# A change to a kernel

A Trainium2 kernel in Tile. Each change is traced through the code before it is run; then its result is given, and at the end why.

## The inputs

From the reference program:

~~~python
D_MODEL = 1024
BATCH = 1
SEQ = 256
DEPTH = 2
GRID_W = 64
MEM_LEN = 256
HEAD_DIM = 64
Q_BLOCK = 128
ROPE_THETA = 10000.0
LN_EPS = 1e-5
RMS_EPS = 1e-6
NA_HEADS = 4
NA_ROWS = 8
NA_COLS = 16
GQA_HEADS = 8
GQA_KV_HEADS = 2
GQA_GROUP = GQA_HEADS // GQA_KV_HEADS
MLA_HEADS = 4
MLA_Q_RANK = 256
MLA_KV_RANK = 128
MLA_NOPE = 64
MLA_ROPE = 32
MLA_V = 64
N_BRANCH = 3
A_WIDTH = NA_HEADS * HEAD_DIM
B_WIDTH = GQA_HEADS * HEAD_DIM
C_WIDTH = MLA_HEADS * MLA_V
IN_SPLITS = (A_WIDTH, A_WIDTH, A_WIDTH,
             B_WIDTH, GQA_KV_HEADS * HEAD_DIM, GQA_KV_HEADS * HEAD_DIM,
             MLA_Q_RANK, MLA_KV_RANK, MLA_ROPE,
             N_BRANCH * D_MODEL)
IN_COLS = sum(IN_SPLITS)
MEM_HEADS = 4
MEM_HEAD_DIM = D_MODEL // MEM_HEADS
D_FF = ((8 * D_MODEL // 3 + 127) // 128) * 128
N_EXPERTS = 8
TOP_K = 2
N_DENSE = (DEPTH + 1) // 2
N_MOE = DEPTH // 2
ALPHA = (2 * DEPTH) ** 0.25
BETA = (8 * DEPTH) ** -0.25
ATT_HEADS = D_MODEL // HEAD_DIM
MAX_REACH = 2048
def setup_inputs(seed=0):
    out = dict(first_inputs(seed))
    for name, value in second_inputs(seed + 1).items():
        if name != "x":
            out[name + "_2"] = value
    return out
def setup_inputs(seed=0):
    import zlib
    import numpy as np
    out = dict(_drawn_inputs(seed))
    spreads = {}
    factors = {'na_rpb': 2.83,
     'gqa_q_norm': 8.0,
     'gqa_k_norm': 8.0,
     'mla_q_norm': 4.377,
     'mla_kv_norm': 3.814,
     'ssm_a_re_2': 200.0,
     'ssm_glu_b_2': 8.0,
     'ssm_a_im_2': 30.76,
     'ssm_log_dt_2': 34.648,
     'ssm_b_re_2': 42.792,
     'ssm_b_im_2': 42.856,
     'ssm_c_re_2': 43.44,
     'ssm_c_im_2': 42.568}
    for name, (base, spread) in spreads.items():
        noise = np.random.default_rng([zlib.crc32(name.encode()), seed]).standard_normal(out[name].shape)
        drawn = base * np.exp(spread * noise) if base else spread * noise
        out[name] = jnp.asarray(drawn.astype(out[name].dtype))
    for name, factor in factors.items():
        out[name] = (out[name] * factor).astype(out[name].dtype)
    return out
~~~

## The kernel

This version passes the check below. Parts that the changes do not touch are left out, as marked.

~~~python
import math
from contextlib import ExitStack, contextmanager
import numpy as np
import concourse.bass as bass
import concourse.tile as tile
from concourse import mybir
from concourse.bass import ds, ts
F32 = mybir.dt.float32
F32R = mybir.dt.float32r
I32 = mybir.dt.int32
AF = mybir.ActivationFunctionType
ALU = mybir.AluOpType
AX = mybir.AxisListType
PSUM = bass.MemoryType.PSUM
P = 128
T = 256
D = 1024
DEPTH = 2
ALPHA = (2 * DEPTH) ** 0.25
LN_EPS = 1e-5
RMS_EPS = 1e-6
D_FF = 2816
# ... lines 23 to 28 stand in the diff
C_PRE = 118
C_PSC = 134
# ... lines 31 to 34 left out
        self.at = [(x, k) for x in xs for k in range(x[0].shape[1])]
# ... lines 36 to 43 left out
class Net:
    def __init__(self, ctx, tc, I):
        self.tc, self.nc, self.I = tc, tc.nc, I
        nc = self.nc
        E = ctx.enter_context
        self.const = E(tc.tile_pool(name="const", bufs=1))
        self.raw = E(tc.tile_pool(name="raw", bufs=RAW))
        self.wh = E(tc.tile_pool(name="wh", bufs=WHL))
        self.wl = E(tc.tile_pool(name="wl", bufs=WHL))
# ... lines 53 to 60 stand in the diff
            nc.sync.dma_start(t, I[n])
            self.cst[n] = t
        self.ident = self.cst["ident"]
        self.pp = self.cst["pp"]
    @contextmanager
    def phase(self, name):
        with self.tc.tile_pool(name=name, bufs=1, reuse_waits="tile") as p:
# ... lines 68 to 75 stand in the diff
        t = self.keep.tile([P, n], F32, tag=tag, name=tag, bufs=bufs)
        src = bass.AP(tensor=row.tensor, offset=row.offset, ap=[[0, P], [1, n]])
# ... lines 78 to 100 stand in the diff
        for a in range(0, kb, step):
            b = min(kb, a + step)
            nc.scalar.copy(H[:, a:b], raw[:, a:b])
            nc.vector.tensor_tensor(L[:, a:b], raw[:, a:b], H[:, a:b].bitcast(F32), op=ALU.subtract)
        return H, L
    def split(self, src, H, L, scale=None):
        nc = self.nc
        if scale is None:
            nc.scalar.copy(H, src)
            nc.vector.tensor_tensor(L, src, H.bitcast(F32), op=ALU.subtract)
        else:
            nc.scalar.activation(H, src, AF.Copy, scale=scale)
            nc.vector.scalar_tensor_tensor(L, src, scale, H.bitcast(F32), op0=ALU.mult, op1=ALU.subtract)
    def mm3(self, ps, sH, sL, mH, mL, first, last, skip=False):
        mm = self.nc.tensor.matmul
        mm(ps, sH, mH, start=first, stop=False, skip_group_check=skip)
        mm(ps, sL, mH, start=False, stop=False, skip_group_check=skip)
        mm(ps, sH, mL, start=False, stop=last, skip_group_check=skip)
    def xT(self, kb, tag, bufs=1):
        pool = self.act
        if tag == "x":
            pool, bufs = self.keep, 2
# ... lines 123 to 145 stand in the diff
    def feat_mm(self, x, w, c0, outs, name="w", bank=False):
        n = len(outs) - 1
        kb = w.shape[0] // P
        for a in range(0, kb, 4):
            b = min(kb, a + 4)
            H, L = self.wtile(w[a * P:b * P, c0:c0 + P * len(outs)], name)
# ... lines 152 to 155 left out
    def transpose_to(self, src, x, k0, half, nblk, gcol=None, bcol=None, scale=None):
        nc = self.nc
        xH, xL = x
# ... lines 159 to 179 left out
    def layer_norm(self, r, idx, half, x):
        nc, v = self.nc, self.nc.vector
        st = self.sm.tile([P, 2, 6], F32, tag="ln_st", name="ln_st")
        mv = self.sm.tile([P, 2], F32, tag="ln_mv", name="ln_mv")
        rs = self.sm.tile([P, 1], F32, tag="ln_rs", name="ln_rs")
        nb = self.sm.tile([P, 1], F32, tag="ln_nb", name="ln_nb")
        for c in range(2):
            v.bn_stats(st[:, c], r[:, ts(c, 512)])
# ... lines 188 to 195 stand in the diff
        v = self.nc.vector
        for c in range(2):
            sl = ts(c, 512)
# ... lines 199 to 206 stand in the diff
        return [self.keep.tile([P, D], F32, tag=f"h{t}", name=f"h{t}", bufs=1) for t in range(2)]
    def embed(self):
        nc = self.nc
        self.h = self.new_h()
        x = self.xT(8, "x")
        rs = [self.rtile(), self.rtile()]
        for t in range(2):
            nc.sync.dma_start(rs[t], self.I["x"][ts(t, P), :])
            self.layer_norm(rs[t], 0, t, x)
        self.affine(rs, 0, self.h)
        return x
    def residual(self, x, w, idx, scale=1.0):
        r = [self.rtile(), self.rtile()]
        def evac(c):
            def f(t, ps):
                self.nc.vector.scalar_tensor_tensor(r[t][:, ts(c, 512)], self.h[t][:, ts(c, 512)], ALPHA, ps,
# ... lines 223 to 247 stand in the diff
            src, scale = pr, 1.0
        v.tensor_reduce(mx, src, axis=AX.X, op=ALU.max)
        v.tensor_scalar(ng, mx, -scale, None, op0=ALU.mult)
        for i in range(2):
            nc.scalar.activation(pr[:, i], src[:, i], AF.Exp, scale=scale, bias=ng[:, i:i + 1],
# ... lines 253 to 259 stand in the diff
        pT = self.act.tile([P, 2, T], F32, tag="pT", name="pT", bufs=4)
        tp = self.tps()
        for t in range(2):
            for kb in range(t + 1 if causal else 2):
                nc.tensor.transpose(tp[:, kb * T + t * P:kb * T + t * P + P], pr[:, t, ts(kb, P)], self.ident)
        if causal:
            nc.scalar.copy(pT[:, 0], tp[:, :T])
            nc.scalar.copy(pT[:, 1, P:], tp[:, T + P:])
        else:
# ... lines 269 to 275 stand in the diff
            mm(o, vs[i][0], pTs[i][:, 0], start=True, stop=False, skip_group_check=True)
            if causal:
                mm(o[:, P:], vs[i][1], pTs[i][:, 1, P:], start=False, stop=True, skip_group_check=True)
            else:
                mm(o, vs[i][1], pTs[i][:, 1], start=False, stop=True, skip_group_check=True)
        return ps[:, :T]
    def rope(self, dst, src, cos, sin, half, tmp):
        v = self.nc.vector
        n = src.shape[1]
        c = cos.unsqueeze(1).to_broadcast([P, n, half])
        s = sin.unsqueeze(1).to_broadcast([P, n, half])
        a, b = src[:, :, :half], src[:, :, half:]
        t1, t2 = tmp[:, 0], tmp[:, 1]
        v.tensor_tensor(t1, a, s, op=ALU.mult)
        v.tensor_tensor(t2, b, s, op=ALU.mult)
        v.tensor_tensor(dst[:, :, :half], a, c, op=ALU.mult)
        v.tensor_tensor(dst[:, :, half:], b, c, op=ALU.mult)
        v.tensor_tensor(dst[:, :, :half], dst[:, :, :half], t2, op=ALU.subtract)
        v.tensor_tensor(dst[:, :, half:], dst[:, :, half:], t1, op=ALU.add)
# ... lines 295 to 299 left out
    def hybrid(self, x, l):
        nc, v, act = self.nc, self.nc.vector, self.act
        I = self.I
# ... lines 303 to 312 left out
        qkT = act.tile([P, 4, T], F32, tag="naqk", name="naqk")
        self.lin_feat(x, w, 0, 512, lambda b, ps: nc.scalar.copy(qkT[:, b], ps), name="wna")
        z = [act.tile([P, 1440], F32, tag=f"z{t}", name=f"z{t}") for t in range(2)]
        def ev(c0, n):
            def f(t, ps):
                if n > 256:
                    nc.scalar.copy(z[t][:, c0:c0 + n // 2], ps[:, :n // 2])
                    nc.vector.tensor_copy(z[t][:, c0 + n // 2:c0 + n], ps[:, n // 2:])
# ... lines 321 to 339 stand in the diff
            return [f[t][:, h * 64:h * 64 + 64] for t in range(2)]
        za = [z[t][:, 0:256] for t in range(2)]
        zv = [z[t][:, 896:1024] for t in range(2)]
        na = [[(qkT[64 * i:64 * i + 64, b], qkT[64 * i:64 * i + 64, 2 + b], hv(za, 2 * b + i)) for i in range(2)]
# ... lines 344 to 346 left out
        kb = act.tile([P, T], F32, tag="kb", name="kb")
# ... lines 348 to 398 left out
        for t in range(2):
# ... lines 400 to 404 left out
            for src, dst in ((qc[t], qcT), (kc[t], kcT)):
                tp = self.tps()
                for h in range(4):
                    nc.tensor.transpose(tp[:96, ts(h, P)], src[:, h], self.ident)
                nc.scalar.copy(dst[:, :, ts(t, P)], tp[:96].rearrange("p (b q) -> p b q", q=P))
# ... lines 410 to 467 stand in the diff
        nc, act = self.nc, self.act
# ... lines 469 to 475 stand in the diff
                s = self.sm.tile([P, T], F32, tag="sil", name="sil", bufs=2)
                nc.scalar.activation(s, ps[:, :T], AF.Silu)
                nc.vector.tensor_tensor(s, s, ps[:, T:], op=ALU.mult)
                self.split(s, hid[0][:, 2 * c + j], hid[1][:, 2 * c + j])
        return self.residual(hid, self.I["ffn_w_down"][0], 3 + 3 * l)
    def route(self, x):
        nc, v, act = self.nc, self.nc.vector, self.act
        I = self.I
        rr = act.tile([P, 8, NE], F32, tag="rtr", name="rtr")
        nc.sync.dma_start(rr, I["moe_router"][0].rearrange("(k p) e -> p k e", p=P))
        H = act.tile([P, 8, NE], F32R, tag="rth", name="rth")
        L = act.tile([P, 8, NE], F32R, tag="rtl", name="rtl")
        self.split(rr, H, L)
        ps = self.mmps("lg")
# ... lines 490 to 499 left out
        mx = [small(f"rmx{i}", [P, 2]) for i in range(2)]
# ... lines 501 to 513 left out
        v.tensor_tensor(d, mx[1], mx[0], op=ALU.subtract)
# ... lines 515 to 518 left out
        self.gate = small("rgate")
        self.mask = small("rmask")
        v.tensor_tensor(self.gate, oh[0], b3(d), op=ALU.mult)
        v.tensor_tensor(eq, oh[1], b3(e), op=ALU.mult)
        v.tensor_tensor(self.gate, self.gate, eq, op=ALU.add)
        v.tensor_tensor(self.mask, oh[0], oh[1], op=ALU.add)
        ps = self.mmps("pos")
        mm = nc.tensor.matmul
        up, on = self.cst["upper"], self.cst["ones"]
# ... lines 528 to 540 left out
        I = self.I
        mm = nc.tensor.matmul
# ... lines 543 to 546 left out
        sl = self.cst["iota128"]
# ... lines 548 to 566 left out
    def expert(self, e, xg, pt, acc):
        nc, v, act = self.nc, self.nc.vector, self.act
        mm = nc.tensor.matmul
        wgu, wd = self.I["moe_w_gu"][0, e], self.I["moe_w_down"][0, e]
        tp = self.tps("pT")
# ... lines 572 to 577 left out
        nc.scalar.copy(ps_, tp[:, :256].rearrange("p (t s) -> p t s", s=P))
        gs = self.sm.tile([P, 1], F32, tag="gslot", name="gslot", bufs=2)
        v.tensor_copy(gs, tp[:, 256:257])
# ... lines 581 to 587 stand in the diff
                    for k in range(2):
                        self.mm3(ps[:, :n], xg[0][:, a + k], xg[1][:, a + k], H[:, k], L[:, k],
# ... lines 590 to 592 left out
            v.tensor_tensor(s[:, :n], s[:, :n], pg[:, :n], op=ALU.mult)
            tp = self.tps("eT")
            nb = n // P
            for k in range(nb):
# ... lines 597 to 603 stand in the diff
                H, L = self.wtile(wd[a * P:b * P, ts(c, 512)], "wd")
                for k in range(a, b):
                    self.mm3(py[c], hid[0][:, k], hid[1][:, k], H[:, k - a], L[:, k - a], k == 0, k == 21)
        for c in range(2):
            yh = act.tile([P, 512], F32R, tag="yh", name="yh")
# ... lines 609 to 619 stand in the diff
            self.cst[n] = act.tile(list(a.shape), F32, name=n)
            nc.sync.dma_start(self.cst[n], a)
        self.route(x)
        hs = [self.keep.tile([P, 2, D], F32R, tag="x" + q, name="hs" + q, bufs=2) for q in "hl"]
        self.hs = [[a[:, t] for t in range(2)] for a in hs]
        acc = self.h
# ... lines 626 to 637 stand in the diff
    def pre_norm(self, l):
        nc, v = self.nc, self.nc.vector
        x = self.xT(8, "x")
        for t in range(2):
            r = self.rtile()
            ss = self.sm.tile([P, 1], F32, tag="pn_s", name="pn_s")
            rs = self.sm.tile([P, 1], F32, tag="pn_r", name="pn_r")
# ... lines 645 to 650 left out
    def post_norm(self, x, w, l, out=None):
        nc, v = self.nc, self.nc.vector
        gg = [self.bcast(self.I["post_norm_2"][l, ts(c, 512)], 512, n) for c, n in enumerate(("lngt", "lnbt"))]
        ps = {}
        for c in range(2):
            def ev(t, p, c=c):
                ps[t, c] = p
            self.lin_tok(x, w, 512 * c, 512, ev, name="wpo")
        for t in range(2):
            s = self.rtile()
            ss = self.sm.tile([P, 2], F32, tag="po_s", name="po_s")
            rs = self.sm.tile([P, 1], F32, tag="po_r", name="po_r")
# ... lines 663 to 666 left out
            for c in range(2):
                sl = ts(c, 512)
# ... lines 669 to 695 left out
    def ssm_prepare(self):
        nc, v, act = self.nc, self.nc.vector, self.act
        I = self.I
        S = [P, 16]
        rot = self.rotp
# ... lines 701 to 745 left out
        re, im, ct, t1 = small("ss_re"), small("ss_im"), small("ss_ct"), small("ss_t1")
        v.scalar_tensor_tensor(im, sn, 2.0, cs, op0=ALU.mult, op1=ALU.mult)
        v.scalar_tensor_tensor(ct, sn, -2.0, sn, op0=ALU.mult, op1=ALU.mult)
        v.scalar_tensor_tensor(re, ct, 1.0, em, op0=ALU.add, op1=ALU.mult)
# ... lines 750 to 765 left out
        for p0 in range(0, 16, 8):
# ... lines 767 to 773 left out
            c0, c1 = self.cmat[:, 0, q8], self.cmat[:, 1, q8]
            tt(c0, cm[0], krb, ALU.mult)
            tt(t5, cm[1], kib, ALU.mult)
            tt(c0, c0, t5, ALU.subtract)
            tt(t5, cm[0], kib, ALU.mult)
            tt(c1, cm[1], krb, ALU.mult)
            v.scalar_tensor_tensor(c1, c1, -1.0, t5, op0=ALU.mult, op1=ALU.subtract)
# ... lines 781 to 787 stand in the diff
            phb, plb = (a[:, q4:q4 + 2].unsqueeze(2).to_broadcast(B) for a in (ph, pl))
# ... lines 789 to 795 left out
            for j, off in ((1, 0.0), (0, 0.25)):
# ... lines 797 to 799 left out
                tt(g, f, g, ALU.subtract)
                v.tensor_scalar(g, g, 0.4999999, -0.4999999, op0=ALU.min, op1=ALU.max)
                nc.scalar.activation(self.rot[:, j, q4:q4 + 2], g, AF.Sin, scale=2 * math.pi)
        self.nsin = rot.tile([P, 16], F32, name="nsin")
# ... lines 804 to 818 stand in the diff
                c = self.rot[:, 0, p, :HT].unsqueeze(1).to_broadcast(B)
                s = self.rot[:, 1, p, :HT].unsqueeze(1).to_broadcast(B)
                m1, m2, z = (act.tile([P, 2, T], F32, tag=n, name=n, bufs=b)
                             for n, b in (("sm1", 5), ("sm2", 2), ("smz", 2)))
                bq, q1, q2, qz = (a.rearrange("p (j t) -> p j t", t=HT) for a in
# ... lines 824 to 831 stand in the diff
                    if h:
                        ini = self.sm.tile([P, 2], F32, tag="sini", name="sini")
                        e = h * HT - 1
                        v.tensor_scalar(ini, z[:, :, e], self.rot[:, 0, p, HT:HT + 1], None, op0=ALU.mult)
# ... lines 836 to 840 left out
                    for j in range(2):
                        v.tensor_tensor_scan(z[:, j, ts(h, HT)], r, m1[:, j, ts(h, HT)], init[j],
# ... lines 843 to 858 stand in the diff
        self.nc.vector.scalar_tensor_tensor(dst, s, 1.0, ps, op0=ALU.add, op1=ALU.mult)
    def even(self, x):
        nc, v, act = self.nc, self.nc.vector, self.act
        I = self.I
        w = I["even_w_in_2"][0]
        re = self.load_tok("rope_e", pool=act)
# ... lines 865 to 913 stand in the diff
            v.tensor_tensor(t2, t2, y, op=ALU.mult)
            nc.scalar.activation(t2, t2, AF.Tanh, scale=math.sqrt(2 / math.pi))
            v.scalar_tensor_tensor(y, t2, 1.0, y, op0=ALU.add, op1=ALU.mult)
            gx = self.xT(4, "sgx")
# ... lines 918 to 920 left out
            def glu(b, ps):
                s = self.sm.tile([P, T], F32, tag="sil", name="sil", bufs=2)
                nc.scalar.activation(s, ps, AF.Tanh, scale=0.5, bias=hb[:, b:b + 1])
                v.scalar_tensor_tensor(s, s, 1.0, y[:, b], op0=ALU.add, op1=ALU.mult)
# ... lines 925 to 930 stand in the diff
        I = self.I
# ... lines 932 to 948 left out
            m = self.sm.tile([P, T], F32, tag="sil", name="pmx", bufs=2)
# ... lines 950 to 953 left out
        self.lin_feat(x, w, 0, 2048, pool, name="wou")
        gs = act.tile([P, 16, T], F32, tag="ogs", name="ogs")
        self.lin_feat(x, w, 2048, 2048, lambda b, ps: self.silu2(gs[:, b], ps), name="wog")
        yx = self.xT(16, "oy")
        for g in range(4):
            def ev(b, ps, g=g):
                b = 4 * g + b
                s = self.sm.tile([P, T], F32, tag="sil", name="sil", bufs=2)
                v.scalar_tensor_tensor(s, ps, self.pp[:, C_PSC + b:C_PSC + b + 1], gs[:, b],
                                       op0=ALU.mult, op1=ALU.mult)
                self.split(s, yx[0][:, b], yx[1][:, b], 0.5)
            self.lin_feat((mixed[0][:, 4 * g:4 * g + 4], mixed[1][:, 4 * g:4 * g + 4]), I["pool_w_2"][0, g], 0, 512,
# ... lines 966 to 981 stand in the diff
            with self.phase("even"):
                self.even(self.pre_norm(0))
        with self.phase("odd"):
# ... lines 985 to 991 left out
    I = {n: a[n] for n in (
        "w_in", "gqa_q_norm", "gqa_k_norm", "mla_w_uq", "mla_w_ukv", "w_proj_a", "w_proj_b", "w_proj_c", "w_out",
        "mem_wq", "mem_wkv", "mem_wo", "ffn_w_gu", "ffn_w_down", "moe_router", "moe_w_gu", "moe_w_down",
        "post_norm_2", "even_w_in_2", "even_w_out_2", "ssm_glu_w_2", "odd_w_in_2", "pool_w_2", "odd_w_out_2")}
# ... lines 996 to 1008 left out
    c0 = np.clip(c - 8, 0, 48)
# ... lines 1010 to 1038 left out
    mult = (dl <= 128).astype(int) + (dl % 4 == 0) + (dl % 16 == 0)
    mult = np.where(dl >= 0, mult, 0)
# ... lines 1041 to 1056 left out
    arrays, I = {}, {}
    for n, v in layout(inputs).items():
        arrays[f"in_{n}_dram"] = v
        I[n] = nc.dram_tensor(f"in_{n}_dram", v.shape, mybir.dt.from_np(v.dtype), kind="ExternalInput").ap()
# ... lines 1061 to 1065 left out
~~~

## The check

Each version is built for the chip and then run in the instruction-level simulator with its race detector on. The run must end, and the outputs must be finite and agree with the reference within bounds. A version can fail by a data race, a semaphore race, a deadlock, NaN or inf, wrong values, a read of memory that it has not written, or a refusal by the build. The simulator fills memory that was never written with NaN and refuses most reads of bytes that still belong to an earlier tile. Tile gives a tile its slot at its first write; tiles of one tag take their slots in the order in which the code first writes them, while other ready work may be reordered; a deadlock over slots is found when the kernel is built.

## Change 1, to the kernel above

~~~diff
--- before.py
+++ after.py
@@ -23,6 +23,12 @@
 NE = 8
 NEG = -1e30
 RAW, WHL = 6, 4
+def AFF(nc):
+    return nc.vector
+def SSE(nc):
+    return nc.gpsimd
+def NRM(nc):
+    return nc.gpsimd
 HT = 128
 C_LNG, C_LNB = 0, 56
 C_MQ, C_MKV = 112, 116
@@ -53,8 +59,9 @@
         self.keep = E(tc.tile_pool(name="keep", bufs=1))
         self.act = None
         self.sm = E(tc.tile_pool(name="sm", bufs=2))
-        self.pm = E(tc.tile_pool(name="pm", bufs=5, space=PSUM))
-        self.pt = E(tc.tile_pool(name="pt", bufs=3, space=PSUM))
+        self.pm = E(tc.tile_pool(name="pm", bufs=3, space=PSUM))
+        self.pt = E(tc.tile_pool(name="pt", bufs=2, space=PSUM))
+        self.ready = {}
         self.cst = {}
         for n in ("ident", "pp"):
             t = self.const.tile(list(I[n].shape), F32, name=n)
@@ -68,8 +75,8 @@
             old, self.act = self.act, p
             yield p
             self.act = old
-    def mmps(self, name="ps"):
-        return self.pm.tile([P, 512], F32, tag="ps", name=name)
+    def mmps(self, name="ps", tag="ps"):
+        return self.pm.tile([P, 512], F32, tag=tag, name=name)
     def tps(self, name="tp"):
         return self.pt.tile([P, 512], F32, tag="tp", name=name)
     def bcast(self, row, n, tag, bufs=1):
@@ -78,23 +85,32 @@
         self.nc.sync.dma_start(t, src)
         return t
     def rsqrt(self, out, var, n, eps, scale=1.0):
-        nc, v = self.nc, self.nc.vector
+        v = self.nc.vector
         ve = self.sm.tile([P, n], F32, tag="rs_v", name="rs_v", bufs=3)
         t = self.sm.tile([P, n], F32, tag="rs_t", name="rs_t", bufs=3)
         v.tensor_scalar(ve, var, scale, eps, op0=ALU.mult, op1=ALU.add)
         v.tensor_scalar(t.bitcast(I32), ve.bitcast(I32), 1, None, op0=ALU.arith_shift_right)
         v.tensor_scalar(out.bitcast(I32), t.bitcast(I32), -1, 0x5F375A86, op0=ALU.mult, op1=ALU.add)
+        v.tensor_scalar(ve, ve, -0.5, None, op0=ALU.mult)
         for _ in range(3):
-            v.tensor_tensor(t, out, out, op=ALU.mult)
-            v.tensor_tensor(t, t, ve, op=ALU.mult)
-            v.tensor_scalar(t, t, -0.5, 1.5, op0=ALU.mult, op1=ALU.add)
-            v.tensor_tensor(out, out, t, op=ALU.mult)
+            if n == 1:
+                v.scalar_tensor_tensor(t, out, out, ve, op0=ALU.mult, op1=ALU.mult)
+            else:
+                v.tensor_tensor(t, out, out, op=ALU.mult)
+                v.tensor_tensor(t, t, ve, op=ALU.mult)
+            v.scalar_tensor_tensor(out, t, 1.5, out, op0=ALU.add, op1=ALU.mult)
+    def fetch(self, src, name="w"):
+        k, n = src.shape
+        raw = self.raw.tile([P, k // P, n], F32, tag="raw", name=f"{name}_r")
+        self.nc.sync.dma_start(raw, src.rearrange("(k p) c -> p k c", p=P))
+        return raw
     def wtile(self, src, name="w"):
         nc = self.nc
         k, n = src.shape
         kb = k // P
-        raw = self.raw.tile([P, kb, n], F32, tag="raw", name=f"{name}_r")
-        nc.sync.dma_start(raw, src.rearrange("(k p) c -> p k c", p=P))
+        raw = self.ready.pop((src.tensor.name, src.offset), None)
+        if raw is None:
+            raw = self.fetch(src, name)
         H = self.wh.tile([P, kb, n], F32R, tag="wh", name=f"{name}_h")
         L = self.wl.tile([P, kb, n], F32R, tag="wl", name=f"{name}_l")
         step = max(1, 1024 // n)
@@ -123,23 +139,33 @@
         H = pool.tile([P, kb, T], F32R, tag=tag + "h", name=tag + "h", bufs=bufs)
         L = pool.tile([P, kb, T], F32R, tag=tag + "l", name=tag + "l", bufs=bufs)
         return H, L
-    def lin_tok(self, x, w, c0, n, evac, halves=(0, 1), name="w"):
+    def lin_tok(self, x, w, c0, n, evac, name="w", tag="ps", lag=False):
         xH, xL = x[0], x[1]
         kb = w.shape[0] // P
-        step = 2
-        ps = {h: self.mmps() for h in halves}
-        for a in range(0, kb, step):
-            b = min(kb, a + step)
-            H, L = self.wtile(w[a * P:b * P, c0:c0 + n], name)
-            for h in halves:
-                for k in range(a, b):
-                    self.mm3(ps[h][:, :n], xH[:, k, ts(h, P)], xL[:, k, ts(h, P)], H[:, k - a], L[:, k - a],
-                             k == 0, k == kb - 1)
-        for h in halves:
+        steps = list(range(0, kb, 2))
+        ps = [self.mmps(tag=tag) for _ in range(2)]
+        tail = steps[-WHL:] if lag else []
+        late = []
+        def go(h, a, H, L):
+            for k in range(a, min(kb, a + 2)):
+                self.mm3(ps[h][:, :n], xH[:, k, ts(h, P)], xL[:, k, ts(h, P)], H[:, k - a], L[:, k - a],
+                         k == 0, k == kb - 1)
+        for a in steps:
+            H, L = self.wtile(w[a * P:min(kb, a + 2) * P, c0:c0 + n], name)
+            go(0, a, H, L)
+            if a in tail:
+                late.append((1, a, H, L))
+            else:
+                go(1, a, H, L)
+        if lag:
+            evac(0, ps[0][:, :n])
+        for q in late:
+            go(*q)
+        for h in range(1 if lag else 0, 2):
             evac(h, ps[h][:, :n])
-    def lin_feat(self, x, w, c0, n, evac, name="w"):
+    def lin_feat(self, x, w, c0, n, evac, name="w", tag="ps"):
         for c in range(0, n, 2 * P):
-            ps = self.mmps()
+            ps = self.mmps(tag=tag)
             self.feat_mm(x, w, c0 + c, [ps[:, ts(i, T)] for i in range(2)], name, bank=True)
             for i in range(2):
                 evac(c // P + i, ps[:, ts(i, T)])
@@ -188,8 +214,8 @@
         v.bn_aggr(mv, st.rearrange("p a b -> p (a b)"))
         self.rsqrt(rs, mv[:, 1:2], 1, LN_EPS)
         v.scalar_tensor_tensor(nb, mv[:, 0:1], -1.0, rs, op0=ALU.mult, op1=ALU.mult)
-        for c in range(2):
-            nc.scalar.activation(r[:, ts(c, 512)], r[:, ts(c, 512)], AF.Identity, scale=rs, bias=nb)
+        nc.scalar.activation(r[:, :512], r[:, :512], AF.Identity, scale=rs, bias=nb)
+        v.tensor_scalar(r[:, 512:], r[:, 512:], rs, nb, op0=ALU.mult, op1=ALU.add)
         if x is not None:
             self.transpose_to(r, x, 0, half, 8, gcol=C_LNG + 8 * idx, bcol=C_LNB + 8 * idx)
     def affine(self, rs, idx, hs):
@@ -199,8 +225,8 @@
             g = self.bcast(self.I["lng"][idx, sl], 512, "lngt")
             b = self.bcast(self.I["lnb"][idx, sl], 512, "lnbt")
             for r, h in zip(rs, hs):
-                v.tensor_tensor(h[:, sl], r[:, sl], g, op=ALU.mult)
-                v.tensor_tensor(h[:, sl], h[:, sl], b, op=ALU.add)
+                AFF(self.nc).tensor_tensor(h[:, sl], r[:, sl], g, op=ALU.mult)
+                AFF(self.nc).tensor_tensor(h[:, sl], h[:, sl], b, op=ALU.add)
     def rtile(self):
         return self.keep.tile([P, D], F32, tag="rt", name="rt", bufs=2)
     def new_h(self):
@@ -223,25 +249,26 @@
                                                     op0=ALU.mult, op1=ALU.add)
             return f
         for c in range(2):
-            self.lin_tok(x, w, c * 512, 512, evac(c), name="wres")
+            self.lin_tok(x, w, c * 512, 512, evac(c), name="wres", lag=(c == 1))
         xo = self.xT(8, "x")
         for t in range(2):
             self.layer_norm(r[t], idx, t, xo)
         self.affine(r, idx, self.h)
         return xo
     def att_scores(self, q, k):
-        ps = self.mmps("sc")
+        ps = self.mmps("sc", "sc")
         n = len(q)
         for t in range(2):
             for j in range(n):
                 self.nc.tensor.matmul(ps[:, ts(t, T)], q[j][:, ts(t, P)], k[j], start=(j == 0), stop=(j == n - 1))
         return ps
-    def att_probs(self, ps, scale, bias=None):
+    def att_probs(self, ps, scale, bias=None, pr=None):
         nc, v = self.nc, self.nc.vector
-        pr = self.act.tile([P, 2, T], F32, tag="pr", name="pr", bufs=2)
-        mx = self.sm.tile([P, 2], F32, tag="mx", name="mx", bufs=3)
-        ng = self.sm.tile([P, 2], F32, tag="ng", name="ng", bufs=3)
-        sm = self.sm.tile([P, 2], F32, tag="sm", name="sm", bufs=3)
+        if pr is None:
+            pr = self.act.tile([P, 2, T], F32, tag="pr", name="pr", bufs=4)
+        mx = self.sm.tile([P, 2], F32, tag="mx", name="mx", bufs=4)
+        ng = self.sm.tile([P, 2], F32, tag="ng", name="ng", bufs=4)
+        sm = self.sm.tile([P, 2], F32, tag="sm", name="sm", bufs=4)
         src = ps.rearrange("p (i k) -> p i k", k=T)
         if bias is not None:
             v.scalar_tensor_tensor(pr, src, scale, bias, op0=ALU.mult, op1=ALU.add)
@@ -253,7 +280,7 @@
                                  accum_out=sm[:, i:i + 1])
         v.reciprocal(sm, sm)
         for i in range(2):
-            v.tensor_scalar(pr[:, i], pr[:, i], sm[:, i:i + 1], None, op0=ALU.mult)
+            NRM(nc).tensor_scalar(pr[:, i], pr[:, i], sm[:, i:i + 1], None, op0=ALU.mult)
         return pr
     def att_pT(self, pr, causal=False):
         nc = self.nc
@@ -269,7 +296,7 @@
             nc.scalar.copy(pT, tp.rearrange("p (k q) -> p k q", q=T))
         return pT
     def att_pv(self, vs, pTs, causal=False):
-        ps = self.mmps("pv")
+        ps = self.mmps("pv", "sc")
         mm = self.nc.tensor.matmul
         for i in range(2):
             o = ps[64 * i:64 * i + 64, :T]
@@ -321,19 +348,19 @@
                 else:
                     nc.scalar.copy(z[t][:, c0:c0 + n], ps)
             return f
+        self.lin_tok(x, w, 512, 512, ev(0, 512), name="wb")
         self.lin_tok(x, w, 1024, 512, ev(512, 512), name="wb")
-        self.lin_tok(x, w, 512, 512, ev(0, 512), name="wb")
         self.lin_tok(x, w, 1536, 416, ev(1024, 416), name="wc")
-        yT = self.xT(8, "y")
+        yT = self.xT(8, "x")
         def attend(pairs, y0, scale, bias=None):
             for b, hs in enumerate(pairs):
                 pTs = []
                 for i, (q, k, _) in enumerate(hs):
-                    bt = None
+                    pr = None
                     if bias is not None:
-                        bt = act.tile([P, 2, T], F32, tag="nab", name="nab", bufs=2)
-                        nc.sync.dma_start(bt, bias[2 * b + i].rearrange("(t q) k -> q t k", q=P))
-                    pTs.append(self.att_pT(self.att_probs(self.att_scores([q], [k]), scale, bt)))
+                        pr = act.tile([P, 2, T], F32, tag="pr", name="nab", bufs=4)
+                        nc.sync.dma_start(pr, bias[2 * b + i].rearrange("(t q) k -> q t k", q=P))
+                    pTs.append(self.att_pT(self.att_probs(self.att_scores([q], [k]), scale, pr, pr)))
                 o = self.att_pv([vv for _, _, vv in hs], pTs)
                 self.split(o, yT[0][:, y0 + b], yT[1][:, y0 + b])
         def hv(f, h):
@@ -410,58 +437,70 @@
         ml = [[(qcT[:, 2 * b + i], kcT[:, 2 * b + i], [vc[t][:, 2 * b + i] for t in range(2)]) for i in range(2)]
               for b in range(2)]
         attend(ml, 6, 96 ** -0.5)
-        gt = {}
-        def gates(c):
-            for br in range(3):
-                for t in range(2):
-                    gt[br, c, t] = act.tile([P, 512], F32, tag=f"gt{t}", name=f"gt{t}", bufs=3)
-                self.lin_tok(x, w, 1952 + 1024 * br + 512 * c, 512,
-                             lambda t, ps, c=c, br=br: nc.scalar.activation(gt[br, c, t], ps, AF.Tanh, scale=0.5),
-                             name="wg")
-        mg = [self.rtile(), self.rtile()]
-        mx = self.xT(8, "x")
-        for c in range(2):
-            gates(c)
-            for br, (nm, k0, kn) in enumerate((("w_proj_a", 0, 2), ("w_proj_b", 2, 4), ("w_proj_c", 6, 2))):
-                def ev_p(t, ps, br=br, c=c):
-                    g = gt[br, c, t]
-                    if br == 0:
-                        v.scalar_tensor_tensor(mg[t][:, ts(c, 512)], g, 1.0, ps, op0=ALU.add, op1=ALU.mult)
-                    else:
-                        v.scalar_tensor_tensor(g, g, 1.0, ps, op0=ALU.add, op1=ALU.mult)
-                        v.tensor_tensor(mg[t][:, ts(c, 512)], mg[t][:, ts(c, 512)], g, op=ALU.add)
-                self.lin_tok((yT[0][:, k0:k0 + kn], yT[1][:, k0:k0 + kn]), I[nm][l], 512 * c, 512, ev_p, name="wp")
+        gt, mg, mx = {}, [], []
+        def gates(br, c):
             for t in range(2):
-                self.transpose_to(mg[t][:, ts(c, 512)], mx, 4 * c, t, 4, scale=0.5)
+                gt[br, c, t] = act.tile([P, 512], F32, tag=f"gt{t}", name=f"gt{t}", bufs=3)
+            self.lin_tok(x, w, 1952 + 1024 * br + 512 * c, 512,
+                         lambda t, ps: nc.scalar.activation(gt[br, c, t], ps, AF.Tanh, scale=0.5), name="wg")
+        def project(br, nm, k0, kn, c):
+            def ev_p(t, ps):
+                g, m = gt[br, c, t], mg[t][:, ts(c, 512)]
+                if br == 0:
+                    v.scalar_tensor_tensor(m, g, 1.0, ps, op0=ALU.add, op1=ALU.mult)
+                else:
+                    v.scalar_tensor_tensor(g, g, 1.0, ps, op0=ALU.add, op1=ALU.mult)
+                    v.tensor_tensor(m, m, g, op=ALU.add)
+            self.lin_tok((yT[0][:, k0:k0 + kn], yT[1][:, k0:k0 + kn]), I[nm][l], 512 * c, 512, ev_p, name="wp", tag="sc")
+        for br, (nm, k0, kn) in enumerate((("w_proj_a", 0, 2), ("w_proj_b", 2, 4), ("w_proj_c", 6, 2))):
+            gates(br, 0)
+            gates(br, 1)
+            if not mg:
+                mg.extend((self.rtile(), self.rtile()))
+            if br == 2:
+                mx = self.xT(8, "x")
+            for c in range(2):
+                project(br, nm, k0, kn, c)
+                if br == 2:
+                    for t in range(2):
+                        self.transpose_to(mg[t][:, ts(c, 512)], mx, 4 * c, t, 4, scale=0.5)
         return self.residual(mx, I["w_out"][l], 1 + 3 * l)
-    def memory_kv(self, l):
-        nc, act = self.nc, self.act
-        memx = self.xT(8, "mem")
-        for t in range(2):
-            m = self.rtile()
-            nc.sync.dma_start(m, self.I["mem"][ts(t, P), :])
-            self.transpose_to(m, memx, 0, t, 8)
-        w = self.I["mem_wkv"][l]
-        self.kmT = act.tile([P, 8, T], F32, tag="kmT", name="kmT")
-        self.vm = act.tile([P, 2, D], F32, tag="vm", name="vm")
-        self.lin_feat(memx, w, 0, D, lambda b, ps: nc.scalar.copy(self.kmT[:, b], ps), name="wmk")
-        for c in range(2):
-            self.lin_tok(memx, w, D + 512 * c, 512,
-                         lambda t, ps, c=c: nc.scalar.copy(self.vm[:, t, ts(c, 512)], ps), name="wmv")
-    def memory_attention(self, x, l):
+    def mem_x(self, tag):
+        x = self.xT(8, tag)
+        m = self.act.tile([P, 2, D], F32, tag="mraw", name="mraw")
+        self.nc.sync.dma_start(m, self.I["mem"].rearrange("(t p) c -> p t c", p=P))
+        for t in range(2):
+            self.transpose_to(m[:, t], x, 0, t, 8)
+        return x
+    def memory_k(self, l, memx, part):
+        if part == 0:
+            self.kmT = self.kvp.tile([P, 8, T], F32, tag="kmT", name="kmT")
+        k = self.kmT
+        self.lin_feat(memx, self.I["mem_wkv"][l], 256 * part, 256,
+                      lambda b, ps: self.nc.scalar.copy(k[:, 2 * part + b], ps), name="wmk")
+    def memory_v(self, l, memx, c):
+        if c == 0:
+            self.vm = self.kvp.tile([P, 2, D], F32, tag="vm", name="vm")
+        vm = self.vm
+        self.lin_tok(memx, self.I["mem_wkv"][l], D + 512 * c, 512,
+                     lambda t, ps: self.nc.scalar.copy(vm[:, t, ts(c, 512)], ps), name="wmv")
+    def memory_attention(self, x, l, memx):
         nc, act = self.nc, self.act
         I = self.I
+        self.memory_v(l, memx, 0)
         qT = act.tile([P, 8, T], F32, tag="qmT", name="qmT")
         self.lin_feat(x, I["mem_wq"][l], 0, D, lambda b, ps: nc.scalar.copy(qT[:, b], ps), name="wmq")
-        yT = self.xT(8, "y")
+        yT = self.xT(8, "x")
+        pTs = [self.att_pT(self.att_probs(self.att_scores([qT[:, 2 * h + j] for j in range(2)],
+                                                          [self.kmT[:, 2 * h + j] for j in range(2)]), 1.0 / 16))
+               for h in range(4)]
+        self.memory_v(l, memx, 1)
         for h in range(4):
-            pT = self.att_pT(self.att_probs(self.att_scores([qT[:, 2 * h + j] for j in range(2)],
-                                                            [self.kmT[:, 2 * h + j] for j in range(2)]), 1.0 / 16))
-            ps = self.mmps("pv")
+            ps = self.mmps("pv", "sc")
             for j in range(2):
                 for kb in range(2):
                     nc.tensor.matmul(ps[:, ts(j, T)], self.vm[:, kb, h * 256 + j * P:h * 256 + j * P + P],
-                                     pT[:, kb], start=(kb == 0), stop=(kb == 1))
+                                     pTs[h][:, kb], start=(kb == 0), stop=(kb == 1))
             self.split(ps.rearrange("p (j q) -> p j q", q=T), yT[0][:, 2 * h:2 * h + 2], yT[1][:, 2 * h:2 * h + 2])
         return self.residual(yT, I["mem_wo"][l], 2 + 3 * l)
     def ffn(self, x, l):
@@ -469,7 +508,7 @@
         w = self.I["ffn_w_gu"][0]
         hid = self.xT(22, "hid")
         for c in range(11):
-            pss = [self.mmps("gu"), self.mmps("gu")]
+            pss = [self.mmps("gu"), self.mmps("gu", "sc")]
             for i in range(2):
                 self.feat_mm(x, w, D_FF * i + 256 * c, [ps[:, ts(i, T)] for ps in pss], "wgu")
             for j, ps in enumerate(pss):
@@ -581,7 +620,7 @@
         hid = [act.tile([P, 22, P], F32R, tag=f"eh{q}", name=f"eh{q}") for q in "hl"]
         for c in range(6):
             n = min(512, D_FF - 512 * c)
-            pa, pg = self.mmps("ea"), self.mmps("eg")
+            pa, pg = self.mmps("ea"), self.mmps("eg", "sc")
             for ps, c0 in ((pa, 512 * c), (pg, D_FF + 512 * c)):
                 for a in range(0, 8, 2):
                     H, L = self.wtile(wgu[a * P:(a + 2) * P, c0:c0 + n], "we")
@@ -597,7 +636,7 @@
                 nc.tensor.transpose(tp[:, ts(k, P)], s[:, ts(k, P)], self.ident)
             self.split(tp[:, :n].rearrange("p (k t) -> p k t", t=P), hid[0][:, 4 * c:4 * c + nb],
                        hid[1][:, 4 * c:4 * c + nb])
-        py = [self.mmps("ey"), self.mmps("ey")]
+        py = [self.mmps("ey"), self.mmps("ey", "sc")]
         for a in range(0, 22, 2):
             b = min(22, a + 2)
             for c in range(2):
@@ -609,11 +648,11 @@
             yl = act.tile([P, 512], F32R, tag="yl", name="yl")
             self.split(py[c], yh, yl, gs)
             for t in range(2):
-                o = self.mmps("eo")
+                o = self.mmps("eo", "sc")
                 mm(o, ps_[:, t], yh, start=True, stop=False)
                 mm(o, ps_[:, t], yl, start=False, stop=True)
                 v.tensor_tensor(acc[t][:, ts(c, 512)], acc[t][:, ts(c, 512)], o, op=ALU.add)
-    def moe(self, x, l, between=None):
+    def moe(self, x, l, between):
         nc, v, act = self.nc, self.nc.vector, self.act
         for n in ("iota8", "iota128", "upper", "ones"):
             a = self.I[n]
@@ -626,12 +665,19 @@
         for t in range(2):
             self.split(self.h[t], self.hs[0][t], self.hs[1][t])
             v.tensor_scalar(self.h[t], self.h[t], ALPHA, None, op0=ALU.mult)
-        self.experts(acc, 0)
-        if between is not None:
-            between()
+        wgu = self.I["moe_w_gu"][0, 0]
+        early = self.rotp.tile([P, 4, 2, 512], F32, tag="rot", name="early")
+        for i in range(4):
+            src = wgu[2 * i * P:(2 * i + 2) * P, :512]
+            nc.sync.dma_start(early[:, i], src.rearrange("(k p) c -> p k c", p=P))
+            self.ready[src.tensor.name, src.offset] = early[:, i]
+        kept, self.ready = self.ready, {}
         n = nc.values_load(self.cmax[0:1, 0:1], min_val=0, max_val=T)
         with self.tc.If(n > P):
             self.experts(acc, P)
+        self.ready = kept
+        self.experts(acc, 0)
+        between()
         for t in range(2):
             self.layer_norm(acc[t], 3 + 3 * l, t, None)
         self.affine(acc, 3 + 3 * l, acc)
@@ -781,7 +827,7 @@
         W = HT + 1
         iot = act.tile([P, W], F32, tag="ssio", name="ssio")
         nc.sync.dma_start(iot, I["iota256"][:, :W])
-        self.rot = rot.tile([P, 2, 16, W], F32, name="rot")
+        self.rot = rot.tile([P, 2, 16, W], F32, tag="rot", name="rot")
         for q4 in range(0, 16, 2):
             B = [P, 2, W]
             it = iot.unsqueeze(1).to_broadcast(B)
@@ -804,15 +850,16 @@
         v.tensor_scalar(self.nsin, self.rot[:, 1, :, HT], -1.0, None, op0=ALU.mult)
     def ssm(self, u):
         nc, v, act = self.nc, self.nc.vector, self.act
-        mm = nc.tensor.matmul
+        mm, g = nc.tensor.matmul, SSE(nc)
         NH = T // HT
         B = [P, 2 * NH, HT]
+        zs = []
         for po in range(4):
-            zs = []
+            del zs[:]
             for pq in range(4):
                 p = 4 * po + pq
                 rows = slice(32 * pq, 32 * pq + 32)
-                ps = self.mmps("bu")
+                ps = self.mmps("bu", "sc")
                 for j in range(2):
                     mm(ps[:, ts(j, T)], self.bmat[rows, po, j], u[rows, po], start=True, stop=True,
                        tile_position=(32 * pq, 0))
@@ -824,8 +871,8 @@
                                   (ps, *(a.rearrange("p j t -> p (j t)") for a in (m1, m2, z))))
                 v.tensor_tensor(q1, bq, c, op=ALU.mult)
                 v.tensor_tensor(q2, bq, s, op=ALU.mult)
-                v.tensor_tensor(m1[:, 0], m1[:, 0], m2[:, 1], op=ALU.add)
-                v.tensor_tensor(m1[:, 1], m1[:, 1], m2[:, 0], op=ALU.subtract)
+                g.tensor_tensor(m1[:, 0], m1[:, 0], m2[:, 1], op=ALU.add)
+                g.tensor_tensor(m1[:, 1], m1[:, 1], m2[:, 0], op=ALU.subtract)
                 r = self.decay[:, p:p + 1].to_broadcast([P, HT])
                 init = [0.0, 0.0]
                 for h in range(NH):
@@ -843,16 +890,19 @@
                                              op0=ALU.mult, op1=ALU.add)
                 v.tensor_tensor(q1, qz, c, op=ALU.mult)
                 v.tensor_tensor(q2, qz, s, op=ALU.mult)
-                v.tensor_tensor(m1[:, 0], m1[:, 0], m2[:, 1], op=ALU.subtract)
-                v.tensor_tensor(m1[:, 1], m1[:, 1], m2[:, 0], op=ALU.add)
+                g.tensor_tensor(m1[:, 0], m1[:, 0], m2[:, 1], op=ALU.subtract)
+                g.tensor_tensor(m1[:, 1], m1[:, 1], m2[:, 0], op=ALU.add)
                 zs.append(m1)
-            ps = self.mmps("sy")
+                if pq < 3:
+                    yield
+            ps = self.mmps("sy", "sc")
             for j in range(2):
                 for pq in range(4):
                     mm(ps[32 * pq:32 * pq + 32, :T], self.cmat[:, j, 4 * po + pq], zs[pq][:, j],
                        start=(j == 0), stop=(j == 1), skip_group_check=True, tile_position=(0, 32 * pq))
             v.scalar_tensor_tensor(u[:, po], u[:, po], self.pp[:, C_D + po:C_D + po + 1], ps[:, :T],
                                    op0=ALU.mult, op1=ALU.add)
+            yield
     def silu2(self, dst, ps):
         s = self.sm.tile([P, T], F32, tag="sil", name="sil", bufs=2)
         self.nc.scalar.activation(s, ps, AF.Tanh, scale=0.5)
@@ -865,49 +915,41 @@
         bias = self.load_tok("dil_bias", pool=act)
         y = act.tile([P, 4, T], F32, tag="su", name="su")
         self.lin_feat(x, w, 4096, 512, lambda b, ps: nc.scalar.copy(y[:, b], ps), name="weu")
+        qkT = [act.tile([P, 8, T], F32, tag=n, name=n) for n in ("eqT", "ekT")]
+        vv = act.tile([P, 2, D], F32, tag="ev", name="ev")
+        gs = act.tile([P, 4, T], F32, tag="egs", name="egs")
         with self.phase("ssm"):
             self.bmat = self.act.tile([P, 4, 2, P], F32, tag="ssb", name="ssb")
             nc.sync.dma_start(self.bmat, I["ssm_b"])
-            self.ssm(y)
-        qkT = [act.tile([P, 8, T], F32, tag=n, name=n) for n in ("eqT", "ekT")]
-        for i in range(2):
-            z = [self.rtile(), self.rtile()]
+            pairs = self.ssm(y)
+            def step(n):
+                for _ in range(n):
+                    next(pairs, None)
+            for i in range(2):
+                z = [self.rtile(), self.rtile()]
+                for c in range(2):
+                    self.lin_tok(x, w, D * i + 512 * c, 512,
+                                 lambda t, ps: nc.scalar.copy(z[t][:, ts(c, 512)], ps), name="weq")
+                    step(2)
+                for t in range(2):
+                    h3 = z[t].rearrange("p (h d) -> p h d", d=64)
+                    tmp = act.tile([P, 2, 16, 8], F32, tag="etmp", name="etmp")
+                    self.rope(h3[:, :, :16], h3[:, :, :16], re[:, t, :8], re[:, t, 8:], 8, tmp)
+                    for a in range(0, 8, 4):
+                        tp = self.tps()
+                        for b in range(4):
+                            nc.tensor.transpose(tp[:, ts(b, P)], z[t][:, ts(a + b, P)], self.ident)
+                        nc.scalar.copy(qkT[i][:, a:a + 4, ts(t, P)], tp.rearrange("p (b q) -> p b q", q=P))
             for c in range(2):
-                self.lin_tok(x, w, D * i + 512 * c, 512,
-                             lambda t, ps, z=z, c=c: nc.scalar.copy(z[t][:, ts(c, 512)], ps), name="weq")
-            for t in range(2):
-                h3 = z[t].rearrange("p (h d) -> p h d", d=64)
-                tmp = act.tile([P, 2, 16, 8], F32, tag="etmp", name="etmp")
-                self.rope(h3[:, :, :16], h3[:, :, :16], re[:, t, :8], re[:, t, 8:], 8, tmp)
-                for a in range(0, 8, 4):
-                    tp = self.tps()
-                    for b in range(4):
-                        nc.tensor.transpose(tp[:, ts(b, P)], z[t][:, ts(a + b, P)], self.ident)
-                    nc.scalar.copy(qkT[i][:, a:a + 4, ts(t, P)], tp.rearrange("p (b q) -> p b q", q=P))
+                self.lin_tok(x, w, 2 * D + 512 * c, 512,
+                             lambda t, ps: nc.scalar.copy(vv[:, t, ts(c, 512)], ps), name="wev")
+                step(2)
+            self.lin_feat(x, w, 4608, 512, lambda b, ps: self.silu2(gs[:, b], ps), name="wegs")
+            step(16)
         qT, kT = qkT
-        gs = act.tile([P, 4, T], F32, tag="egs", name="egs")
-        self.lin_feat(x, w, 4608, 512, lambda b, ps: self.silu2(gs[:, b], ps), name="wegs")
-        vv = act.tile([P, 2, D], F32, tag="ev", name="ev")
-        for c in range(2):
-            self.lin_tok(x, w, 2 * D + 512 * c, 512,
-                         lambda t, ps, c=c: nc.scalar.copy(vv[:, t, ts(c, 512)], ps), name="wev")
         mx = self.xT(8, "x")
         smx = self.xT(4, "smx")
-        with self.phase("eatt"):
-            ga = {}
-            def gate(b, ps):
-                ga[b] = self.act.tile([P, T], F32, tag="ega", name="ega", bufs=4)
-                self.silu2(ga[b], ps)
-            for b in range(8):
-                if b % 2 == 0:
-                    self.lin_feat(x, w, 3072 + P * b, 256, lambda i, ps, b=b: gate(b + i, ps), name="wega")
-                pTs = [self.att_pT(self.att_probs(self.att_scores([qT[64 * i:64 * i + 64, b]], [kT[64 * i:64 * i + 64, b]]),
-                                                  0.125, bias), True) for i in range(2)]
-                o = self.att_pv([[vv[:, t, 64 * (2 * b + i):64 * (2 * b + i) + 64] for t in range(2)]
-                                 for i in range(2)], pTs, True)
-                m = self.sm.tile([P, T], F32, tag="sil", name="sil", bufs=2)
-                v.scalar_tensor_tensor(m, o, 0.5, ga[b], op0=ALU.mult, op1=ALU.mult)
-                self.split(m, mx[0][:, b], mx[1][:, b])
+        with self.phase("glu"):
             t2 = self.act.tile([P, 4, T], F32, tag="sg", name="sg")
             nc.scalar.activation(t2, y, AF.Square)
             v.tensor_scalar(t2, t2, 0.044715, 1.0, op0=ALU.mult, op1=ALU.add)
@@ -925,6 +967,22 @@
                 v.tensor_tensor(s, s, gs[:, b], op=ALU.mult)
                 self.split(s, smx[0][:, b], smx[1][:, b], 0.125)
             self.lin_feat(gx, I["ssm_glu_w_2"][0], 0, 512, glu, name="wglu")
+        with self.phase("eatt"):
+            ga = {}
+            def gate(b, ps):
+                ga[b] = self.act.tile([P, T], F32, tag="ega", name="ega", bufs=4)
+                self.silu2(ga[b], ps)
+            for b in range(8):
+                pTs = [self.att_pT(self.att_probs(self.att_scores([qT[64 * i:64 * i + 64, b]],
+                                                                  [kT[64 * i:64 * i + 64, b]]), 0.125, bias), True)
+                       for i in range(2)]
+                if b % 2 == 0:
+                    self.lin_feat(x, w, 3072 + P * b, 256, lambda i, ps: gate(b + i, ps), name="wega")
+                o = self.att_pv([[vv[:, t, 64 * (2 * b + i):64 * (2 * b + i) + 64] for t in range(2)]
+                                 for i in range(2)], pTs, True)
+                m = self.sm.tile([P, T], F32, tag="sil", name="sil", bufs=2)
+                v.scalar_tensor_tensor(m, o, 0.5, ga[b], op0=ALU.mult, op1=ALU.mult)
+                self.split(m, mx[0][:, b], mx[1][:, b])
         self.post_norm(Cat(mx, smx), I["even_w_out_2"][0], 0)
     def odd(self, x, out):
         nc, v, act = self.nc, self.nc.vector, self.act
@@ -966,16 +1024,26 @@
                           ev, name="wpl")
         self.post_norm(yx, I["odd_w_out_2"][0], 1, out)
     def run(self, out):
-        x = self.embed()
-        for l in range(DEPTH):
-            with self.phase(f"hyb{l}"):
-                x = self.hybrid(x, l)
-            with self.phase(f"mem{l}"):
-                self.memory_kv(l)
-                x = self.memory_attention(x, l)
-            if l == 0:
-                with self.phase("ffn"):
-                    x = self.ffn(x, l)
+        with self.phase("kv") as self.kvp:
+            with self.phase("start"):
+                memx = self.mem_x("x")
+                x = self.embed()
+                for i in range(4):
+                    self.memory_k(0, memx, i)
+            for l in range(DEPTH):
+                with self.phase(f"hyb{l}"):
+                    x = self.hybrid(x, l)
+                with self.phase(f"mem{l}"):
+                    memx = self.mem_x("mem")
+                    with self.phase("matt"):
+                        x = self.memory_attention(x, l, memx)
+                    if l == 0:
+                        for i in range(2):
+                            self.memory_k(1, memx, i)
+                        with self.phase("ffn"):
+                            x = self.ffn(x, l)
+                        for i in range(2, 4):
+                            self.memory_k(1, memx, i)
         with self.phase("rot") as self.rotp:
             with self.phase("moe"):
                 self.moe(x, l, self.ssm_prepare)
~~~

### Trace

1. The diff, hunk by hunk.
- `AFF` is VectorE; `SSE` and `NRM` are GpSimd.
- `pm` goes from 5 to 3 slots per tag with a second tag `sc`; `pt` goes from 3 to 2.
- `rsqrt` folds −0.5 into `ve`.
- `wtile` can take its raw tile from `self.ready`.
- `lin_tok` gains `tag` and `lag`; `lin_feat` gains `tag`.
- `layer_norm` splits its columns over ScalarE and VectorE; `affine` stays on VectorE.
- `residual` lags c = 1.
- Scores and `pv` move to `sc`; `pr` gets 4 slots; normalisation moves to GpSimd.
- `hybrid`: `yT` joins tag `x`, the bias is loaded into `pr`, gates and projections are reordered.
- Memory K/V move to pool `kv`; four `pT` tiles are held.
- `ffn` and `expert` move some tiles to `sc`.
- `moe`: `early` shares tag `rot`; the `If` comes first.
- `ssm` becomes a generator on `sc` with GpSimd adds.
- `even` interleaves it; `glu` precedes `eatt`.
- `run` nests new phases.

2. PSUM total. `ps` 3 + `sc` 3 + `tp` 2 = 8 banks. The Trainium skill, "PSUM — Partial Sum Buffer", gives 8 banks of 2 KiB per partition, and `[P, 512]` fp32 is one bank. It fits exactly. Every user of `ps` must now work with 3 slots, which step 9 tests.

3. `rsqrt`. With `ve` = −0.5·v, `t = out*out*ve` and `out = (t + 1.5)*out` form the same Newton step. The seed reads `ve` before the scaling line. For n = 1 the scalar `out` is `[P, 1]`. In `layer_norm`, `rs` and `nb` are both fp32 pointers and the halves `:512` and `512:` are disjoint. Values are unchanged up to rounding.

4. GpSimd operands. The same skill page says GpSimd cannot touch PSUM. `pr` and `sm` come from `act` and `sm`; `m1` and `m2` from `act`. All are SBUF. The reads of `bq`, which is PSUM, stay on `v`. Each GpSimd op works lane by lane on the same partitions. The bias form `scalar_tensor_tensor(pr, src, scale, pr)` has output and second input on identical elements, written first by `dma_start(pr, bias[...])`.

5. `lag`. Can the held weights exhaust `wh`/`wl`? For kb = 8, steps = [0, 2, 4, 6], all four in `tail`: 4 tiles in 4 slots. For kb = 22, 11 steps, tail = [14, 16, 18, 20]; earlier tiles are freed by `go(1, a, ...)` in the loop. `for q in late: go(*q)` needs no new weight tile, and k still ascends for h = 1, with `start` at k = 0. The c = 0 banks are freed by `evac`. Closed by `steps[-WHL:]`.

6. Tag `x`, 2 slots, A and B.
- `memx` A, embed `x` B; `memory_k(0, memx, 0..3)` frees A.
- `yT` A. `mx` needs B: the last reader of `x` is `gates(2, 1)`, written before `mx = self.xT(8, "x")`. It needs `gt` slots, which `project(1, ...)` frees; `gt{t}` holds at most tiles (br,0), (br,1) and one more in 3 slots.
- `residual`'s `xo` takes A after `project(2, ..., 1)`.
- `memory_attention`: `yT` B, `xo` A after `wmq`. `ffn`: `xo` B. Layer 1 repeats with the same alternation.
No third tile is live.

7. Memory K/V. `kmT` blocks 2·part + b cover 0..7 over parts 0..3; layer 1 gets parts 0, 1 before `ffn` and 2, 3 after, all before `hyb1`. The new `kmT` waits only for layer 0's scores. Four `pTs` fill `pT`'s 4 slots; their readers need `vm` half 1, which `memory_v(l, memx, 1)` writes using `ps` and no `pT`. SBUF at `ffn`: raw 24, wh/wl 32, `x` 32, `h` 8, `rt` 8, bcast 4, kv 16, mem 24, `hid` 44 = 192 KiB plus small tiles, against about 208. The remainder cannot be summed, as those lines are left out.

8. `moe` and `ssm`. `early` is 4·2·512·4 = 16384 B, `rot` 2·16·129·4 = 16512 B, one slot. The keys for rows 0, 256, 512, 768 at column 0 match `wgu[a*P:(a+2)*P, c0:c0+n]` for e = 0, c = 0. `kept` hides them from the `If` body; `experts(acc, 0)` reads them before `between()` writes `rot`. The line that writes `cmax` and the body of `experts` are left out. In `expert`, `py[1]` holds one `sc` slot and `eo` cycles through two. `ssm` yields 4 times per `po`, 16 in all; `step` is called for 8 + 4 + 16, so it finishes inside its phase. `zs` holds 4 of 5 `sm1` slots.

9. `post_norm` is untouched but draws on the shrunk tag: `self.lin_tok(x, w, 512 * c, 512, ev, name="wpo")`, default `tag="ps"`, no `lag`. Its `ev` only stores: `ps[t, c] = p`. First writes come in the order (0,0), (1,0), (0,1), (1,1). Before the change four tiles sat in 5 slots; now three slots go to the first three, and (1,1) waits for a release.

10. Can (0,1) finish while (1,1) waits? In `even`, `Cat(mx, smx)` has 8 + 4 = 12 blocks, so steps = [0, 2, 4, 6, 8, 10]. Each weight tile is read by `go(0, a)` and `go(1, a)`. With `go(1, ·)` blocked, steps 0, 2, 4, 6 take all 4 `wh` slots and keep them. Step 8's `nc.scalar.copy(H...)` has no slot, so (0,1) never reaches k = 11. Reordering does not help: 6 tiles exceed 4 slots. In `odd` it is 8 steps.

11. Can (0,0) or (1,0) be released without their c = 1 partner? The reading lines are left out. The printed lines show every reader written after both `lin_tok` calls, a per-row `ss` of shape `[P, 2]` (one entry per c), one `rs` of shape `[P, 1]` per t, and then `for c in range(2): sl = ts(c, 512)`. So `rs` for t = 0 depends on (0,1), and `rs` for t = 1 on (1,1). The banks are kept in `ps` instead of being evacuated, which is the layout of a bank read again in that last loop, after `rs`. On that reading the cycle is: release of (0,0) needs `rs`, `rs` needs (0,1) complete, (0,1) needs a fifth `wh` slot, that slot needs `go(1, 0)`, and `go(1, 0)` needs a `ps` slot. (1,0) is held in the same way by (1,1).

12. Weighing. The new engine assignments, the `x` rotation, `lag`, the K/V pool and `early` each close on a printed line. Open items are the SBUF remainder and unseen users of `tp` at 2 slots; both are only possible. The printed fault is four stored `ps` tiles against 3 slots, combined with 6 weight steps against 4 slots. It does not depend on the schedule, and a slot deadlock is found when the kernel is built, ahead of anything the simulator would meet. It would dissolve only if (0,0) were last read before `rs` exists. The forecast is a deadlock over `ps` and `wh` slots in the first `post_norm`.

Verdict before the run: it deadlocks (chance of passing: 9 in 100).

### Result

The version deadlocked.

~~~text
DeadlockException: Deadlock detected!
Tile lngt_28620 (needed by I-28621, InstDMACopy from kernel.py::85) is waiting for a slot of tag 'lngt' (without tag= or offset=, a tile's tag is its name) of pool 'keep' (bufs=1); all of that tag's slots are held by lngt_26690.
Tile lnbt_28622 (needed by I-28623, InstDMACopy from kernel.py::85) is waiting for a slot of tag 'lnbt' (without tag= or offset=, a tile's tag is its name) of pool 'keep' (bufs=1); all of that tag's slots are held by lnbt_26692.
Tile ps_26805 (needed by I-26818, InstMatmult from kernel.py::132) is waiting for a slot of tag 'ps' (without tag= or offset=, a tile's tag is its name) of pool 'pm' (bufs=3); all of that tag's slots are held by ps_26694, ps_26695, ps_26804.
Tile wpo_h_26880 (needed by I-26882, InstTensorCopy from kernel.py::119) is waiting for a slot of tag 'wh' of pool 'wh' (bufs=4); all of that tag's slots are held by wpo_h_26808, wpo_h_26826, wpo_h_26844, wpo_h_26862.
Tile wou_r_27224 (needed by I-27225, InstDMACopy from kernel.py::105) is waiting for a slot of tag 'raw' of pool 'raw' (bufs=6); all of that tag's slots are held by wou_r_27058, wou_r_27088, wou_r_27141, wou_r_27171, wpo_r_26878, wpo_r_26896.
If the tiles on a line above must be live at the same time, raise bufs= for their tag or give some of them another tag.
  line 1130, in kernel: with tile.TileContext(nc) as tc:
~~~

## Trying a fix

Steps 9 to 11 found it: `ps_26694`, `ps_26695`, `ps_26804` fill `ps`, so `ps_26805` waits, and `wpo_h_26880` waits behind four `wh` holders. The `lngt`, `lnbt` and `wou_r_27224` waits likely follow. Column c = 1 needs banks outside `ps`.

~~~diff
--- before.py
+++ after.py
@@ -702,5 +702,5 @@
             def ev(t, p, c=c):
                 ps[t, c] = p
-            self.lin_tok(x, w, 512 * c, 512, ev, name="wpo")
+            self.lin_tok(x, w, 512 * c, 512, ev, name="wpo", tag=("ps", "sc")[c])
         for t in range(2):
             s = self.rtile()
~~~

Each `post_norm` now stores two tiles in `ps` and two in `sc`, three slots each, so `go(1, ...)` can run and return its `wh` slots. PSUM stays at 8 banks. Earlier `sc` users in `even` are evacuated before `post_norm`, and `odd` prints none. Both calls are covered. The risk left is a fault the build stop hid: a race, wrong values, or a slot wait in left-out lines of `odd`. Chance of passing: 85 in 100.

The patched version passed the check.

The run confirms that moving c = 1 to `sc` closes the slot cycle, in the check and not on a chip. The patch cures the fault: the first `post_norm` column call keeps two `ps` slots, the second takes two of the three `sc` slots. It adds no explicit dependency and undoes no line of the change; the c = 1 tiles now wait for the earlier users of their `sc` slots instead of for `ps` slots. It leaves one `sc` slot free while those banks are held. The races and wrong values that the forecast allowed for did not appear.

## Why change 1 failed

The rule comes from the code and the message's closing advice: tiles that are live together need that many slots of their tag. Before the change, 5 slots of `ps` held the four stored tiles of `post_norm` with one to spare. That the c = 0 banks are last read after `rs` remains likely, since those lines are left out.

On a chip. The build stops while the instructions are being ordered, so no program exists and nothing reaches a chip.

The trace in hindsight. Steps 9 and 10 decided it, and both hold. Step 11 rested on left-out lines for the last reader of the c = 0 banks; the message shows those banks unreleased when the build stopped.

Steps 7 and 8 also rested on left-out lines (small tiles, `cmax`, `experts`), so step 12 said too much when it let `early` close on a printed line. Step 7 also said too much of the readers of the four `pTs`: by the column slice `h * 256 + j * P`, only heads 2 and 3 read half 1 of `vm`, and heads 0 and 1 read half 0. Neither point bears on the deadlock. The patched version differs from the failing one in one line only, so the SBUF remainder and `tp` at 2 slots cause no failure in the check.

To carry over. When a change lowers `bufs` of a tag, in PSUM or in SBUF, count the tiles live at once for every user of that tag, unchanged code included, above all callbacks that store a tile for later instead of reading it out at once. Then check whether the blocked tile also pins weight slots that its neighbours need in order to finish.
